# A change to a kernel

A Trainium2 kernel in Tile for eight cores. Each change is traced through the code before it is run; then its result is given, and at the end why.

## The inputs

From the reference program:

~~~python
D_MODEL = 1024
BATCH = 1
SEQ = 1024
DEPTH = 1
D_MIX = D_MODEL
ATTN_HEADS = 8
ATTN_KV_HEADS = 2
ATTN_HEAD_DIM = 64
ATTN_GROUP = ATTN_HEADS // ATTN_KV_HEADS
WINDOW = 128
BLOCK = 128
N_BUCKETS = 32
MAX_DISTANCE = 128
GDN_HEADS = 4
GDN_HEAD_DIM = 128
CONV_K = 5
CHUNK = 64
N_DIR = 2
D_FF = 4 * D_MODEL
EPS = 1e-6
ATTN_Q = ATTN_HEADS * ATTN_HEAD_DIM
ATTN_KV = ATTN_KV_HEADS * ATTN_HEAD_DIM
GDN_W = GDN_HEADS * GDN_HEAD_DIM
D_IN = ATTN_Q + 2 * ATTN_KV + 4 * GDN_W + 2 * N_DIR * GDN_HEADS
SPLIT_POINTS = (ATTN_Q,
                ATTN_Q + ATTN_KV,
                ATTN_Q + 2 * ATTN_KV,
                ATTN_Q + 2 * ATTN_KV + 3 * GDN_W,
                ATTN_Q + 2 * ATTN_KV + 4 * GDN_W,
                ATTN_Q + 2 * ATTN_KV + 4 * GDN_W + N_DIR * GDN_HEADS)
kernel_name = "hymba_swa_gdn_relu2_encoder"
_drawn_inputs = setup_float32
def setup_float32(seed: int = 0) -> dict:
    key = jax.random.key(0)
    ks = jax.random.split(key, 16)
    nrm = lambda k, shape, scale: jax.random.normal(k, shape, dtype=jnp.float32) * scale
    gain = lambda k, shape: 1.0 + 0.02 * jax.random.normal(k, shape, dtype=jnp.float32)
    dt = jnp.exp(jax.random.uniform(ks[7], (DEPTH, N_DIR, GDN_HEADS), minval=math.log(1e-3), maxval=math.log(1e-1)))
    return {
        "x": nrm(ks[0], (BATCH, SEQ, D_MODEL), 1.0),
        "norm_mix_w": gain(ks[1], (DEPTH, D_MODEL)),
        "w_in": nrm(ks[2], (DEPTH, D_MODEL, D_IN), D_MODEL ** -0.5),
        "rel_bias": nrm(ks[3], (N_BUCKETS, ATTN_HEADS), 0.5),
        "attn_sink": nrm(ks[4], (DEPTH, ATTN_HEADS), 1.0),
        "conv_w": nrm(ks[5], (DEPTH, CONV_K, 3 * GDN_W), CONV_K ** -0.5),
        "gdn_a_log": jnp.log(jax.random.uniform(ks[6], (DEPTH, N_DIR, GDN_HEADS), minval=1.0, maxval=16.0)),
        "gdn_dt_bias": dt + jnp.log(-jnp.expm1(-dt)),
        "gdn_norm_w": gain(ks[8], (DEPTH, GDN_HEAD_DIM)),
        "w_out": nrm(ks[9], (DEPTH, D_MIX, D_MODEL), D_MIX ** -0.5),
        "norm_ffn_w": gain(ks[10], (DEPTH, D_MODEL)),
        "w_ffn_in": nrm(ks[11], (DEPTH, D_MODEL, D_FF), D_MODEL ** -0.5),
        "w_ffn_out": nrm(ks[12], (DEPTH, D_FF, D_MODEL), D_FF ** -0.5),
        "norm_final_w": gain(ks[13], (D_MODEL,)),
    }
def setup_float32(seed=0):
    import zlib
    import numpy as np
    out = dict(_drawn_inputs(seed))
    spreads = {}
    factors = {'norm_mix_w': 3.943,
     'attn_sink': 64.0,
     'gdn_norm_w': 6.504,
     'norm_ffn_w': 11.493,
     'norm_final_w': 20.031,
     'rel_bias': 3.047}
    for name, (base, spread) in spreads.items():
        noise = np.random.default_rng([zlib.crc32(name.encode()), seed]).standard_normal(out[name].shape)
        drawn = base * np.exp(spread * noise) if base else spread * noise
        out[name] = __import__('jax').numpy.asarray(drawn.astype(out[name].dtype))
    for name, factor in factors.items():
        out[name] = (out[name] * factor).astype(out[name].dtype)
    return out
def setup_inputs():
    return {k: jnp.asarray(v).astype(jnp.bfloat16) for k, v in setup_float32(0).items()}
~~~

## The kernel

This version passes the check below. Parts that the changes do not touch are left out, as marked.

~~~python
import contextlib
import math
import ml_dtypes
import numpy as np
import concourse.bass as bass
from concourse import mybir
from concourse.libnrt import PhysicalAddress, get_dma_mask_from_physical, logical_to_physical_core_id
BF = mybir.dt.bfloat16
F32 = mybir.dt.float32
ALU = mybir.AluOpType
AF = mybir.ActivationFunctionType
AX = mybir.AxisListType
NEG = -1.0e30
EPS = 1e-6
def input_shard_spec():
    return {}
def _buckets(rel):
    nb, max_exact = 16, 8
    base = np.where(rel > 0, nb, 0)
    n = np.abs(rel)
    lr = np.log(np.maximum(n, 1).astype(np.float32) / np.float32(max_exact)) / np.float32(math.log(128 / max_exact))
    large = np.minimum(max_exact + (lr.astype(np.float32) * np.float32(nb - max_exact)).astype(np.int32), nb - 1)
    return base + np.where(n < max_exact, n, large)
def _tables():
# ... lines 25 to 56 left out
    return bf(ca), bf(cb1), bf(cb2), bf(oh), pm
def _route(arm, rank):
    phys = logical_to_physical_core_id(arm.logical - arm.logical % 8 + rank, arm.node_id_4) % 128
    pa = PhysicalAddress.from_phys(phys)
    return dict(pid=pa.pnc, routing_id=pa.rid, dma_engine_mask=get_dma_mask_from_physical(int(arm) % 128, phys))
def _engines(arm, src_rank, dst_rank):
    ph = [logical_to_physical_core_id(arm.logical - arm.logical % 8 + r, arm.node_id_4) % 128 for r in (src_rank, dst_rank)]
    return bin(get_dma_mask_from_physical(ph[0], ph[1])).count("1")
def kernel(tc, ins, outs):
    nc = tc.nc
    sp, act, dve, pe, pool = nc.sync, nc.scalar, nc.vector, nc.tensor, nc.gpsimd
# ... lines 68 to 73 left out
    hdram = nc.dram_tensor("hankel_rows", [8, 512], BF)
    POOL = [mybir.EngineType.Pool]
# ... lines 76 to 90 left out
    with tc.sbuf_pool(name="sb", bufs=1) as sb, tc.psum_pool(name="ps", bufs=1) as psp:
        def ps(tag="c"):
            return psp.tile([128, 512], F32, name="ps_" + tag, tag=tag, bufs=2)
        def psf():
            return ps("f")
        def t(shape, dt=BF, name=None, tag=None, bufs=1):
            return sb.tile(shape, dt, name=name, tag=tag or name, bufs=bufs)
        def t2(shape, dt=BF, name=None):
            return t(shape, dt, name, "s2", S2)
        def t8(shape, name):
            return t(shape, BF, name, "s8", S8)
        def r4(ap, a=4):
            return ap.rearrange("p (a b) -> p a b", a=a)
        def ch(ap, i):
            return ap[:, i * 128:(i + 1) * 128]
        def fl(ap):
            return ap.rearrange("p a b -> p (a b)")
        def bc(ap, n=128):
            return ap.unsqueeze(2).to_broadcast([128, ap.shape[1], n])
# ... lines 110 to 120 left out
        W = {(hf, li): t([128, 4, 128], name=f"W{hf}_{li}") for hf in range(2) for li in range(5)}
# ... lines 122 to 131 left out
        def load_x(b):
            dst = xh[:, b, :] if b < 4 else x4[:]
            sp.dma_start(out=dst, in_=x_in[bass.ds((b + d_sp * (7 - 2 * b)) * 128, 128), :])
        wq = t8([128, 3, 8, 128], "wqkv")
        def load_wq(j):
            sp.dma_start(out=wq[:, j], in_=w_in[:, :, bass.ds(768 + j * 512 + h_sp * 128, 128)])
        load_x(0)
        ca = t([128, 392], name="ca")
        sp.dma_start(out=ca[:], in_=ca_d[bass.ds(d_sp, 1), :, :].rearrange("o p f -> p (o f)"))
        P_, I_, PERM, JP = ca[:, 0:128], ca[:, 128:256], ca[:, 256:261], ca[:, 264:392]
        nmv = t([8, 128], name="nmv")
        sp.dma_start(out=nmv[:], in_=ins["norm_mix_w"].rearrange("o (k f) -> (o k) f", f=128))
        cwv = t([5, 3, 128], name="cwv")
        sp.dma_start(out=cwv[:], in_=ins["conv_w"][0].rearrange("t (j f) -> t j f", j=3)[:, :, bass.ds(h_sp * 128, 128)])
        load_x(1)
        load_wq(1)
# ... lines 148 to 150 left out
        wab_all = t([128, 8, 16], name="wab_all")
        sp.dma_start(out=wab_all[:], in_=w_in[:, :, 2816:2832])
        gsc = t([128, 24], name="gsc")
        sp.dma_start(out=gsc[:, 0:8], in_=ins["gdn_a_log"][0].rearrange("d h -> (d h)").partition_broadcast(128))
        sp.dma_start(out=gsc[:, 8:16], in_=ins["gdn_dt_bias"][0].rearrange("d h -> (d h)").partition_broadcast(128))
        sp.dma_start(out=gsc[:, 16:24], in_=ins["attn_sink"][0].partition_broadcast(128))
        cb1 = t([128, 1024], name="cb1")
        sp.dma_start(out=cb1[:], in_=cb1_d[:, :])
        load_wq(2)
        load_wq(0)
        cb2 = t([128, 1024], name="cb2")
        sp.dma_start(out=cb2[:], in_=cb2_d[:, :])
        MB = [[cbx[:, 128 + i * 128:256 + i * 128] for i in range(7)] for cbx in (cb1, cb2)]
        oh = t([33, 512], name="oh")
        sp.dma_start(out=oh[:], in_=oh_d[bass.ds(d_sp, 1), :, :].rearrange("o p f -> p (o f)"))
        rb = t([33, 8], name="rb")
        dve.memset(rb[32:33, :], 1.0)
        sp.dma_start(out=rb[0:32, :], in_=ins["rel_bias"][:, :])
        pm = t([128, 1], F32, name="pm")
        sp.dma_start(out=pm[:], in_=pm_d[bass.ds(pid, 1), :, :].rearrange("o p f -> p (o f)"))
        wah = [t8([128, 4, 768], f"wa{i}") for i in range(2)]
        for i in range(2):
            for k in range(4):
                sp.dma_start(out=wah[i][:, k], in_=w_in[:, i * 4 + k, 0:768])
        wz = t8([128, 8, 512], "wz")
        for k in range(8):
            sp.dma_start(out=wz[:, k, :], in_=w_in[:, k, 2304:2816])
        fnv = t([9, 128], name="fnv")
        sp.dma_start(out=fnv[0:8, :], in_=ins["norm_ffn_w"].rearrange("o (k f) -> (o k) f", f=128))
        sp.dma_start(out=fnv[8:9, :], in_=ins["gdn_norm_w"][:, :])
        qkv_o = t([128, 3, 512], name="qkv_o")
        k_r = t([128, 512], name="k_r")
        vq_r = t([128, 2, 512], name="vq_r")
        gs_o = t([128, 8], F32, name="gs_o")
        gs_r = t([128, 8], F32, name="gs_r")
        send = t2([128, 8, 128], name="send")
        recv = t2([128, 8, 128], name="recv")
        es = contextlib.ExitStack()
        cc = es.enter_context(tc.collective(replica_groups=[list(range(8))], shared_outs=[k_r[:], vq_r[:], gs_r[:], recv[:]], sems=4))
        sem_g, sem_k, sem_v, sem_a = cc.sems
        def pair_send(dst, srcs, sem):
            for arm in tc.SwitchCoreId(POOL):
                route = _route(arm, (arm.logical % 8) ^ 1)
                cc.remote_dma(dst, srcs, remote_sem=sem, **route)
                cc.wait_inc(sem, _engines(arm, (arm.logical % 8) ^ 1, arm.logical % 8), acquire=[dst], expected_ns=2500)
        vcol = t([128, 32], F32, name="vcol")
        NMW, NFW, GNW, CW = vcol[:, 0:8], vcol[:, 8:16], vcol[:, 16:17], vcol[:, 17:32]
# ... lines 198 to 204 left out
        def x_stats(b):
            xb = xh[:, b, :] if b < 4 else x4[:]
            jk = t2([128, 1024], name="junk")
            act.activation(jk[:, 0:576], xb[:, 0:576], AF.Square, scale=1.0 / 32, accum_out=ssx[:, b:b + 1])
            dve.scalar_tensor_tensor(out=jk[:, 576:1024], in0=xb[:, 576:1024], scalar=1.0 / 1024, in1=xb[:, 576:1024],
                                     op0=ALU.mult, op1=ALU.mult, accum_out=ssx[:, 5 + b:6 + b])
        def x_rstd(lo, hi):
            dve.tensor_tensor(out=rsx[:, lo:hi], in0=ssx[:, lo:hi], in1=ssx[:, 5 + lo:5 + hi], op=ALU.add)
            act.activation(rsx[:, lo:hi], rsx[:, lo:hi], AF.Ln, bias=epsb[:, 0:1])
            act.activation(rsb[:, lo:hi], rsx[:, lo:hi], AF.Exp, scale=-0.5)
        def x_rows(lo, hi):
            pr = psf()
            n = (hi - lo) * 128
            for b in range(lo, hi):
                pe.matmul(ch(pr, b - lo), rsb[:, b:b + 1].to_broadcast([128, 128]), P_, start=True, stop=True)
            pe.matmul(pr[:, n:n + hi - lo], P_, rsb[:, lo:hi], start=True, stop=True)
            act.copy(rrow[:, 128 + lo * 128:128 + hi * 128], pr[:, 0:n])
            dve.tensor_copy(rct[:, 1 + lo:1 + hi], pr[:, n:n + hi - lo])
        def x_step(b):
            xb = xh[:, b, :] if b < 4 else x4[:]
            pts = []
            for q in range(2):
                pt = ps("ab"[q])
                pts.append(pt)
                for i in range(4):
                    k = q * 4 + i
                    pe.matmul(pt[:, i * 128:(i + 1) * 128], xb[:, k * 128:(k + 1) * 128], P_, start=True, stop=True)
            act.copy(xT[:, 0:4, 128 + b * 128:256 + b * 128], r4(pts[0][:]))
            dve.tensor_copy(xT[:, 4:8, 128 + b * 128:256 + b * 128], r4(pts[1][:]))
        def warm(n, pw=None):
            for _ in range(n):
                pe.matmul((pw or pwm)[:], ones_b[:], ones_b[:].unsqueeze(1).to_broadcast([128, 4, 128]), start=True, stop=True)
        def after(b_, a_):
            tc.add_manual_dep(b_.ins, a_.ins.name, mybir.DependencyInfo(mybir.DependencyClass.NoSync, mybir.DependencyReason.DATA), reason="activation table order")
        def proj(j, c0, c1, pp):
            for k in range(8):
                pe.matmul(pp, wq[:, j, k, :], xT[:, k, 128 + c0:128 + c1], start=(k == 0), stop=(k == 7))
        cdiag = t([128, 3, 5, 128], name="cdiag", tag="s4", bufs=4)
        def make_cdiag(j, eng):
            eng.tensor_tensor(out=cdiag[:, j], in0=I_.unsqueeze(1).to_broadcast([128, 5, 128]),
                              in1=CW[:, j * 5:j * 5 + 5].unsqueeze(2).to_broadcast([128, 5, 128]), op=ALU.mult)
        def conv_mm(j, pp):
            for i, tap in enumerate((0, 1, 2, 3, 4)):
                pe.matmul(pp[:], cdiag[:, j, tap, :], pj[:, j, tap:tap + 512], start=(i == 0), stop=(i == 4))
        def conv_silu(j, pp, split=False):
            th = t([128, 512], F32, name="th", bufs=2)
            for c_ in ((slice(0, 256), slice(256, 512)) if split else (slice(0, 512),)):
                act.activation(th[:, c_], pp[:, c_], AF.Tanh, scale=0.5)
                dve.scalar_tensor_tensor(out=qkv_o[:, j, c_], in0=th[:, c_], scalar=1.0, in1=pp[:, c_], op0=ALU.add, op1=ALU.mult)
        def conv(j, pp):
            conv_mm(j, pp)
            conv_silu(j, pp)
        ngg = [t([128, 4], F32, name=f"ngg{i}") for i in range(2)]
        beta = [t([128, 4], F32, name=f"beta{i}") for i in range(2)]
        UB = [cb1[:, 0:128], cb2[:, 0:128]]
# ... lines 260 to 263 left out
        def split_g(f):
            dve.tensor_scalar(out=gh[f][:], in0=ngg[f][:], scalar1=-1.0, scalar2=None, op0=ALU.mult)
            dve.scalar_tensor_tensor(out=gl[f][:], in0=ngg[f][:], scalar=-1.0, in1=gh[f][:], op0=ALU.mult, op1=ALU.subtract)
# ... lines 267 to 272 left out
        ssk = [t([128, 8], F32, name=f"ssk{i}") for i in range(2)]
        E1 = t([128, 2, 4, 128], F32, name="E1", tag="s4", bufs=4)
        E2 = t([128, 2, 4, 128], F32, name="E2", tag="s4", bufs=4)
        kbvb = t([128, 2, 4, 256], name="kbvb", tag="s4", bufs=4)
        nwu = t([128, 2, 4, 256], name="nwu", tag="s4", bufs=4)
        kd = t2([128, 2, 4, 128], name="kd")
        qkT = t2([128, 2, 4, 128], name="qkT")
        Fm = t2([128, 2, 4, 128], name="Fm")
        RQ = t2([128, 2, 4, 128], name="RQ")
        qe = t2([128, 2, 4, 128], name="qe")
        An = [t([128, 4, 128], name=f"An{i}") for i in range(2)]
        X = [t([128, 4, 128], name=f"X{i}") for i in range(2)]
        XT = [t([128, 4, 128], name=f"XT{i}") for i in range(2)]
# ... lines 286 to 289 left out
        def gate_mm(f):
            pg = psf()
            for lhs, o in ((UB[f], pg[:, 0:4]), (ones_b[:], pg[:, 4:8])):
                pe.matmul(o, lhs, gh[f][:], start=True, stop=False)
                pe.matmul(o, lhs, gl[f][:], start=False, stop=True)
            return pg
        def gate_fin(f, pg):
            dve.tensor_scalar(out=gcn[f][:], in0=pg[:, 0:4], scalar1=-1.0, scalar2=None, op0=ALU.mult)
            dve.tensor_copy(gc[f][:], pg[:, 0:8])
            dve.tensor_tensor(out=ekd[f][:], in0=gc[f][:, 4:8], in1=gc[f][:, 0:4], op=ALU.subtract)
            act.activation(egc[f][:], gc[f][:], AF.Exp)
        def make_G(f):
            pG = ps()
            for i in range(4):
                g_mm(f, i, ch(pG, i), True)
            return pG
        def g_mm(f, i, o, last):
            pe.matmul(o, gh[f][:, i:i + 1].to_broadcast([128, 128]), UB[f], start=True, stop=False)
            pe.matmul(o, gl[f][:, i:i + 1].to_broadcast([128, 128]), UB[f], start=False, stop=last)
        def make_E1(f, pG):
            d1 = t([128, 512], F32, name="dd", tag="th", bufs=2)
            for i in range(4):
                if i % 2 == 0 or f == 1:
                    act.activation(ch(d1, i), ch(pG, i), AF.Relu, bias=gcn[f][:, i:i + 1])
                else:
                    dve.tensor_scalar(out=ch(d1, i), in0=ch(pG, i), scalar1=gcn[f][:, i:i + 1], scalar2=0.0, op0=ALU.add, op1=ALU.max)
            act.activation(fl(E1[:, f, 0:2]), d1[:, 0:256], AF.Exp, scale=-1.0)
            act.activation(fl(E1[:, f, 2:4]), d1[:, 256:512], AF.Exp, scale=-1.0)
            eb = t([128, 512], name="eb", bufs=2)
            act.activation(eb[:], pG[:], AF.Exp)
            ebs[f] = eb
        def make_E2(f, pG):
            act.activation(ekd[f][:], ekd[f][:], AF.Exp)
            d2 = t([128, 512], F32, name="d2", tag="th", bufs=2)
            for i in range(4):
                act.activation(ch(d2, i), ch(pG, i), AF.Relu, bias=gc[f][:, i:i + 1], scale=-1.0)
            act.activation(fl(E2[:, f]), d2[:], AF.Exp, scale=-1.0)
            pool.tensor_tensor(out=E2[:, f], in0=E2[:, f], in1=UB[f].unsqueeze(1).to_broadcast([128, 4, 128]), op=ALU.mult)
        def pre_A1(f, sq):
            pss = ps()
# ... lines 330 to 336 left out
            if f == 0:
                proj(0, 0, 512, ppq[:])
            dve.tensor_scalar(out=ssk[f][:, 0:4], in0=pss[:, 0:4], scalar1=4 * EPS, scalar2=None, op0=ALU.add)
            dve.reciprocal(nbr[f][:], ssk[f][:, 0:4])
            dve.scalar_tensor_tensor(out=nbr[f][:], in0=nbr[f][:], scalar=-1.0, in1=beta[f][:], op0=ALU.mult, op1=ALU.mult)
            for i in range(4):
                dve.scalar_tensor_tensor(out=An[f][:, i, :], in0=ch(pk, i), scalar=nbr[f][:, i:i + 1], in1=E1[:, f, i, :], op0=ALU.mult, op1=ALU.mult)
        def pre_A2(f):
            m1 = t([128, 4, 128], name="m1", bufs=1)
            dve.tensor_tensor(out=m1[:], in0=An[f][:], in1=MB[f][0].unsqueeze(1).to_broadcast([128, 4, 128]), op=ALU.mult)
            px = ps()
            for i in range(4):
                pe.matmul(ch(px, i), I_, I_, start=True, stop=False)
                pe.matmul(ch(px, i), m1[:, i, :], I_, start=False, stop=True)
            dve.tensor_tensor(out=X[f][:], in0=m1[:], in1=I_.unsqueeze(1).to_broadcast([128, 4, 128]), op=ALU.add)
            act.copy(fl(XT[f][:]), px[:])
            dve.tensor_tensor(out=skb[f][:], in0=nbr[f][:], in1=egc[f][:, 0:4], op=ALU.mult)
        def half(ap, b, o):
            return ap.rearrange("p (q two b) -> p q two b", two=2, b=b)[:, :, o, :]
        LV = (2, 4, 8, 16, 32, 64)
        def level_w(f, li):
# ... lines 358 to 364 left out
            if b < 64:
                dst = half(fl(Wt[:]), b, od)
            else:
                dst = fl(Wt[:]).rearrange("p (q b) -> p q b", b=b)
            mk = half(MB[f][li + 1], b, od)
            nq = 64 // b
            dve.tensor_tensor(out=dst.rearrange("p (a q) b -> p a q b", a=4), in0=pw[:, 0:256].rearrange("p (a q b) -> p a q b", a=4, b=b),
                              in1=mk.unsqueeze(1).to_broadcast([128, 4, nq, b]), op=ALU.mult)
        def level_x(f, li):
# ... lines 374 to 381 left out
            xo = half(fl(XT[f][:]), b, od)
            dve.tensor_tensor(out=xo, in0=pz[:, 0:256].rearrange("p (q b) -> p q b", b=b), in1=xo, op=ALU.add)
            if b < 64:
                for i in range(4):
# ... lines 386 to 389 left out
        def k_side(f):
            pk = ps()
            for i in range(4):
                pe.matmul(ch(pk, i), ch(kT[f], i), I_, start=True, stop=True)
            dve.tensor_tensor(out=kbvb[:, f, :, 0:128], in0=r4(pk[:]), in1=bc(skb[f][:]), op=ALU.mult)
            for i in range(4):
                act.activation(kd[:, f, i, :], ch(pk, i), AF.Copy, scale=ekd[f][:, i:i + 1])
        def v_side(f):
            pv = ps()
            for i in range(4):
                pe.matmul(ch(pv, i), ch(vT[f], i), I_, start=True, stop=True)
            for i in range(4):
                act.activation(kbvb[:, f, i, 128:256], ch(pv, i), AF.Copy, scale=rkb[f][:, i:i + 1])
        def q_side(f):
            pq = ps()
            for i in range(4):
                pe.matmul(ch(pq, i), ch(kT[f], i), ch(qT[f], i), start=True, stop=True)
            dve.tensor_tensor(out=qkT[:, f], in0=r4(pq[:]), in1=E2[:, f], op=ALU.mult)
            pool.tensor_tensor(out=fl(qe[:, f]), in0=ebs[f][:], in1=qT[f], op=ALU.mult)
        def q_sq(f):
            sq = t([128, 512], name="sqk", bufs=2)
            pool.tensor_tensor(out=sq[:], in0=qT[f], in1=qT[f], op=ALU.mult)
            pss = ps()
            for i in range(4):
                pe.matmul(pss[:, i:i + 1], ch(sq, i), ones_b[:, 0:1], start=True, stop=True)
            dve.tensor_scalar(out=ssk[f][:, 4:8], in0=pss[:, 0:4], scalar1=4 * EPS, scalar2=None, op0=ALU.add)
        def rscales(f):
            pool.tensor_tensor(out=rkb[f][:], in0=ssk[f][:, 0:4], in1=nhalf[:], op=ALU.pow)
            pool.tensor_tensor(out=rq[f][:], in0=ssk[f][:, 4:8], in1=nhalf[:], op=ALU.pow)
            pool.tensor_tensor(out=rkb[f][:], in0=rkb[f][:], in1=beta[f][:], op=ALU.mult)
            pool.tensor_scalar(out=rkb[f][:], in0=rkb[f][:], scalar1=0.5, scalar2=None, op0=ALU.mult)
            pool.tensor_scalar(out=rq[f][:], in0=rq[f][:], scalar1=128.0 ** -0.5, scalar2=None, op0=ALU.mult)
        def post_T(f):
            for c2 in range(2):
                pn = ps()
                for i in range(2):
                    n = c2 * 2 + i
                    pe.matmul(pn[:, i * 256:(i + 1) * 256], XT[f][:, n, :], kbvb[:, f, n, :], start=True, stop=True)
                dst = nwu[:, f, c2 * 2:c2 * 2 + 2, :]
                if c2 == f:
                    act.copy(dst, r4(pn[:], 2))
                else:
                    dve.tensor_copy(dst, r4(pn[:], 2))
        def post_F(f):
            pf = ps()
            pr = ps()
            order = range(4) if f == 0 else range(3, -1, -1)
            for i in order:
                pe.matmul(ch(pf, i), nwu[:, f, i, 0:128], kd[:, f, i, :], start=True, stop=True)
            for i in order:
                pe.matmul(ch(pr, i), nwu[:, f, i, 0:128], qkT[:, f, i, :], start=True, stop=True)
            act.copy(fl(Fm[:, f]), pf[:])
            dve.tensor_tensor(out=fl(RQ[:, f]), in0=pr[:], in1=fl(qe[:, f]), op=ALU.add)
        S32 = t([128, 128], F32, name="S32")
        scan_state = {"S": None}
        def scan(n):
# ... lines 446 to 448 left out
            if n < 7:
                pe.matmul(pst[:, 0:128], kd[:, f, i, :], nwu[:, f, i, 128:256], start=True, stop=(n == 0))
                if n > 0:
                    pe.matmul(pst[:, 0:128], Fm[:, f, i, :], S_bf[:], start=False, stop=True)
                S_new = t([128, 128], name="S_bf", bufs=3)
                if n == 0:
                    dve.tensor_copy(S_new[:], pst[:, 0:128])
                    dve.tensor_copy(S32[:], pst[:, 0:128])
                else:
                    eg = egc[f][:, 4 + i:5 + i]
                    dve.scalar_tensor_tensor(out=S_new[:], in0=S32[:], scalar=eg, in1=pst[:, 0:128], op0=ALU.mult, op1=ALU.add)
                    dve.scalar_tensor_tensor(out=S32[:], in0=S32[:], scalar=eg, in1=pst[:, 0:128], op0=ALU.mult, op1=ALU.add)
                scan_state["S"] = S_new
            po = pst[:, 128:256]
# ... lines 463 to 465 left out
            slot = 2 * n + d_a if n < 4 else 2 * (7 - n) + 1 - d_a
            dst = send[:, bass.ds(slot, 1), :].rearrange("p o f -> p (o f)")
            act.activation(dst, po[:, 0:128], AF.Copy, scale=rq[f][:, i:i + 1])
        front = tc.manual_schedule(engines={mybir.EngineType.PE, mybir.EngineType.Activation, mybir.EngineType.DVE})
        front.__enter__()
# ... lines 471 to 476 left out
        for b in range(5):
            x_stats(b)
            if b == 0:
                act.copy(vcol[:, 0:8], pv[:, 0:8])
                dve.tensor_copy(CW, pv[:, 8:23])
                pool.tensor_tensor(out=wq[:, 1], in0=wq[:, 1], in1=bc(NMW), op=ALU.mult)
                make_cdiag(1, pool)
                for j in (2, 0):
                    pool.tensor_tensor(out=wq[:, j], in0=wq[:, j], in1=bc(NMW), op=ALU.mult)
                    make_cdiag(j, pool)
            if b == 4:
                x_rstd(0, 5)
# ... lines 489 to 504 left out
        gal = t([128, 4], F32, name="gal")
        for i, e in enumerate((sel, sel2, sel + 8, sel2 + 8)):
            dve.tensor_copy(gal[:, i:i + 1], gsc[:, bass.ds(e, 1)])
        ealog = t([128, 2], F32, name="ealog")
        act.activation(ealog[:], gal[:, 0:2], AF.Exp)
        pw2 = ps("b")
        warm(3, pw2)
# ... lines 512 to 523 left out
        be = t([128, 2, 4], F32, name="be")
        dve.tensor_tensor(out=ga[:], in0=pab3[:, 0:2, :], in1=gal[:, 2:4].unsqueeze(2).to_broadcast([128, 2, 4]), op=ALU.add)
        xw = t([128, 8, 384], name="xw", tag="s6", bufs=2)
        def mk_xw(*ks):
            for k in ks:
                e, hh_ = (pool, h_g) if k > 5 else (dve, h_v)
                e.tensor_scalar(out=xw[:, k, :], in0=xT[:, k, bass.ds(hh_ * 128, 384)], scalar1=NMW[:, k:k + 1], scalar2=None, op0=ALU.mult)
        act.activation(ge[:], ga[:], AF.Abs)
        act.activation(ge[:], ge[:], AF.Exp, scale=-1.0)
        act.activation(ge[:], ge[:], AF.Ln, bias=1.0)
        act.activation(be[:], pab3[:, 2:4, :], AF.Exp, scale=-1.0)
        act.preload_act_table_set("exp_and_others")
        mk_xw(0, 1)
        dve.scalar_tensor_tensor(out=ge[:], in0=ga[:], scalar=0.0, in1=ge[:], op0=ALU.max, op1=ALU.add)
        dve.tensor_scalar(out=ngg[0][:], in0=ge[:, 0], scalar1=ealog[:, 0:1], scalar2=None, op0=ALU.mult)
        split_g(0)
        dve.tensor_scalar(out=gs_o[:, 0:4], in0=ge[:, 1], scalar1=ealog[:, 1:2], scalar2=None, op0=ALU.mult)
        dve.tensor_scalar(out=be[:], in0=be[:], scalar1=1.0, scalar2=None, op0=ALU.add)
        dve.reciprocal(be[:], be[:])
        dve.tensor_copy(gs_o[:, 4:8], be[:, 1])
# ... lines 544 to 550 left out
        B = {}
# ... lines 552 to 562 left out
        act.copy(hv[:], ph[0:8, :])
        sp.dma_start(out=hdram[:, :], in_=hv[:])
        H = t([128, 8, 384], name="H", tag="s6", bufs=2)
        for h in range(8):
            sp.dma_start(out=H[:, h], in_=bass.AP(hdram, h * 512, [[1, 128], [1, 384]]))
        B["H"] = H
        sqk = t([128, 512], name="sqk", bufs=2)
        dve.tensor_tensor(out=sqk[:], in0=qkv_o[:, 1], in1=qkv_o[:, 1], op=ALU.mult)
        mk_xw(5)
# ... lines 572 to 581 left out
        def make_xw():
            dve.tensor_copy(rw[:], rrow[:, bass.ds(h_v * 128, 384)])
            dve.tensor_copy(rwin[:, 0:3], rct[:, bass.ds(h_v, 3)])
            dve.tensor_scalar(out=rwin[:, 3:4], in0=rwin[:, 1:2], scalar1=0.5, scalar2=None, op0=ALU.mult)
# ... lines 586 to 607 left out
        def xown():
            B["xown"] = t2([128, 1024], name="xown")
            pool.tensor_copy(B["xown"][:], xh[:, bass.ds(h_g, 1), :].rearrange("p o f -> p (o f)"))
        def u_z(kk):
            def a():
                if kk == 0:
                    B["pz"] = ps("b")
                for k in (2 * kk, 2 * kk + 1):
                    pe.matmul(B["pz"][:], xw[:, k, 128:256], wz[:, k, :], start=(k == 0), stop=(k == 7))
            def b():
                tz = t2([128, 512], F32, name="tz")
                B["tz"] = act.activation(tz[:], B["pz"][:], AF.Tanh, scale=rwin[:, 3:4])
                sz = t2([128, 512], name="sz")
                B["sz"] = sz
                dve.scalar_tensor_tensor(out=sz[:], in0=tz[:], scalar=1.0, in1=B["pz"][:], op0=ALU.add, op1=ALU.mult)
            units.append((a, b if kk == 3 else None))
        def u_qproj(part):
            def a():
                if part == 0:
                    B["pp"] = psf()
                for k in (2 * part, 2 * part + 1):
                    pe.matmul(B["pp"][:], wq[:, 0, k, :], xT[:, k, 128:640], start=(k == 0), stop=(k == 7))
            def b():
                dve.tensor_tensor(out=pj[:, 0, 2:514], in0=B["pp"][:], in1=rrow[:, 128:640], op=ALU.mult)
            units.append((a, b if part == 3 else None))
        def u_qhalo():
            def a():
                B["pp2"] = psf()
                proj(0, 512, 514, B["pp2"][:, 0:2])
            def b():
                dve.tensor_tensor(out=pj[:, 0, 514:516], in0=B["pp2"][:, 0:2], in1=rrow[:, 640:642], op=ALU.mult)
            units.append((a, b))
        def u_conv(j, part):
            def a():
                if part == 0:
                    B["pc"] = psf()
                for tap in ((0, 1), (2, 3, 4))[part]:
                    pe.matmul(B["pc"][:], cdiag[:, j, tap, :], pj[:, j, tap:tap + 512], start=(tap == 0), stop=(tap == 4))
            def b():
                conv_silu(j, B["pc"])
                pair_send(vq_r[:, 0 if j == 2 else 1], qkv_o[:, j], sem_v)
            units.append((a, b if part == 1 else None))
# ... lines 650 to 652 left out
        nsk = t([128, 8], F32, name="nsk")
        pool.tensor_scalar(out=nsk[:], in0=gsc[:, 16:24], scalar1=-1.0, scalar2=None, op0=ALU.mult)
        def wa(k):
            return wah[k // 4][:, k % 4]
        def u_qa(j, part):
            def a():
                if j == 0 and part == 0:
                    B["pq"] = psf()
                for k in range(part * 4, part * 4 + 4):
                    for g in range(2):
                        hh = g * 4 + j
                        pe.matmul(B["pq"][g * 64:g * 64 + 64, j * 128:(j + 1) * 128], wa(k)[:, hh * 64:(hh + 1) * 64], xw[:, k, 255:127:-1],
                                  start=(k == 0), stop=(k == 7))
            def b():
                dve.scalar_tensor_tensor(out=qa[:], in0=r4(B["pq"][:]), scalar=0.125, in1=rw[:, 255:127:-1].unsqueeze(1).to_broadcast([128, 4, 128]),
                                         op0=ALU.mult, op1=ALU.mult)
            units.append((a, b if (j == 3 and part == 1) else None))
        def u_ka(part):
            def a():
                if part == 0:
                    B["pk"] = psf()
                for k in range(part * 2, part * 2 + 2):
                    pe.matmul(B["pk"][:, 0:384], wa(k)[:, 512:640], xw[:, k, :], start=(k == 0), stop=(k == 7))
            units.append((a, (lambda: dve.tensor_tensor(out=ka[:], in0=B["pk"][:, 0:384], in1=rw[:], op=ALU.mult)) if part == 3 else None))
        def u_va(s, part):
            def a():
                if s == 0 and part == 0:
                    B["pv"] = ps("b")
                for k in range(part * 4, part * 4 + 4):
                    pe.matmul(B["pv"][:, s * 128:(s + 1) * 128], xw[:, k, s * 128:(s + 1) * 128], wa(k)[:, 640:768], start=(k == 0), stop=(k == 7))
            def b():
                for i in range(3):
                    act.activation(va[:, i], B["pv"][:, i * 128:(i + 1) * 128].rearrange("p (g f) -> p g f", g=2), AF.Copy, scale=rwin[:, i:i + 1])
            units.append((a, b if s == 2 and part == 1 else None))
        mneg = t([128, 8], F32, name="mneg")
        den = t([128, 8], F32, name="den")
        esk = t([128, 8], F32, name="esk")
        heads = {}
        def S_score(h):
            g, j = h // 4, h % 4
            pS = ps("ffbcfcfc"[h])
            pe.matmul(pS[:, 0:384], qa[g * 64:g * 64 + 64, j, :], ka[g * 64:g * 64 + 64, :], start=True, stop=True)
            Sn = t([128, 384], F32, name="Sn", tag="th", bufs=2)
            dve.tensor_tensor_reduce(out=Sn[:], in0=pS[:, 0:384], in1=B["H"][:, h, :], scale=-1.0, scalar=nsk[:, h:h + 1], op0=ALU.add, op1=ALU.min, accum_out=mneg[:, h:h + 1])
            heads[h] = [pS, Sn, None]
        def S_exp(h):
            P = t([128, 384], name="P", bufs=3)
            B["exp"] = act.activation(P[:], heads[h][1][:], AF.Exp, scale=-1.0, bias=mneg[:, h:h + 1], accum_out=den[:, h:h + 1])
            heads[h][2] = P
        def S_tr(h):
            pt, _, P = heads[h]
            for s_ in range(3):
                pe.matmul(ch(pt, s_), ch(P, s_), I_, start=True, stop=True)
            if h % 2 == 0:
                act.copy(B["pT"][:, h, 0:384], pt[:, 0:384])
            else:
                dve.tensor_copy(B["pT"][:, h, 0:384], pt[:, 0:384])
        hs = [0]
        def HS():
            n = hs[0]
            hs[0] += 1
            if 0 <= n - 1 < 8:
                S_exp(n - 1)
            if 0 <= n < 8:
                S_score(n)
            if 0 <= n - 1 < 8:
                S_tr(n - 1)
        def u_esk(g):
            hs = slice(g * 4, g * 4 + 4)
            dve.tensor_tensor(out=esk[:, hs], in0=gsc[:, 16 + g * 4:20 + g * 4], in1=mneg[:, hs], op=ALU.add)
            B["esk"] = act.activation(esk[:, hs], esk[:, hs], AF.Exp)
            dve.tensor_tensor(out=den[:, hs], in0=den[:, hs], in1=esk[:, hs], op=ALU.add)
            dve.reciprocal(den[:, hs], den[:, hs])
        def u_pv(g):
            pO = ps("b")
            for j in range(4):
                for s_ in range(3):
                    pe.matmul(pO[:, j * 64:(j + 1) * 64], ch(B["pT"][:, g * 4 + j], s_), va[:, s_, g, :], start=(s_ == 0), stop=(s_ == 2))
            hs = slice(g * 4, g * 4 + 4)
            dve.tensor_tensor(out=B["mix"][:, g * 256:(g + 1) * 256].rearrange("p (j f) -> p j f", f=64),
                              in0=pO[:, 0:256].rearrange("p (j f) -> p j f", f=64), in1=den[:, hs].unsqueeze(2).to_broadcast([128, 4, 64]), op=ALU.mult)
        def u_mixT():
            cell = {}
            def a():
                pt = ps("b")
                cell["p"] = pt
                for i in range(4):
                    pe.matmul(ch(pt, i), ch(B["mix"], i), JP, start=True, stop=True)
            def b():
                act.copy(fl(B["mixT"][:, 0:4, :]), cell["p"][:])
            units.append((a, b))
        wo = [t8([128, 4, 1024], f"wo{i}") for i in range(2)]
        def res_x(q):
            ph = psf()
            B["ph%d" % q] = ph
            for i in range(4):
                d = q * 4 + i
                pe.matmul(ch(ph, i), B["xown"][:, d * 128:(d + 1) * 128], I_, start=(i == 0), stop=False)
        def res_mix(ds, half_):
            for d in ds:
                for f in range(4):
                    last = half_ == 1 and f == 3 and d % 4 == 3
                    pe.matmul(ch(B["ph%d" % (d // 4)], d % 4), wo[half_][:, f, d * 128:(d + 1) * 128], B["mixT"][:, half_ * 4 + f, :], start=False, stop=last)
        for i in range(2):
            for k in range(4):
                for q in range(2):
                    sp.dma_start(out=wo[i][:, k, q * 512:(q + 1) * 512], in_=w_out[:, i * 4 + k, q * 512:(q + 1) * 512])
        w1 = []
        def load_w1(i):
            w1.append(t8([128, 8, 512], f"w1_{i}"))
            for k in range(8):
                sp.dma_start(out=w1[i][:, k], in_=w1_in[:, k, i * 512:(i + 1) * 512])
        w2 = []
        def load_w2(i):
            w2.append(t8([128, 8, 512], f"w2_{i}"))
            if i < 4:
                for k in range(8):
                    sp.dma_start(out=w2[i][:, k], in_=w2_in[:, i * 8 + k, 0:512])
            else:
                q, kk = (i - 4) // 2, (i % 2) * 16
                w2v = w2[i][:].rearrange("p k (two n) -> p (k two) n", two=2)
                for k in range(0, 16, 2):
                    sp.dma_start(out=w2v[:, k:k + 2], in_=w2_in[:, kk + k:kk + k + 2, 512 + q * 256:768 + q * 256])
        for p_ in range(2):
            u_conv(2, p_)
# ... lines 778 to 790 left out
        def sides2(f):
            q_sq(f)
            rscales(f)
            v_side(f)
            q_side(f)
# ... lines 796 to 802 left out
        def lev(f, li):
            level_w(f, li)
            level_x(f, li)
        make_xw()
        lev(0, 0)
        sqr = t([128, 512], name="sqk", bufs=2)
        dve.tensor_tensor(out=sqr[:], in0=k_r[:], in1=k_r[:], op=ALU.mult)
        pre_A1(1, sqr)
# ... lines 811 to 829 left out
        F(9)
        dve.tensor_scalar(out=H[:, :, 0:128], in0=H[:, :, 0:128], scalar1=pm[:, 0:1], scalar2=None, op0=ALU.add)
        post_F(0)
        k_side(1)
# ... lines 834 to 841 left out
        B["pT"] = t8([128, 8, 512], "pT")
        B["mix"] = t2([128, 512], name="mix")
        for n in range(4, 8):
            scan(n)
        cc.remote_dma_broadcast_einops(recv[:], send[:], remote_sem=sem_a, rearrange="R p S f -> S p R f")
        cc.wait_inc(sem_a, 16, acquire=[recv[:]], expected_ns=2500)
        es.close()
        for n in range(5):
# ... lines 850 to 865 left out
        for i in range(4):
            pe.matmul(pw3[:, 0:384], ones_b[:], heads[7][2][:], start=True, stop=True)
        B["mixT"] = mixT = t2([128, 8, 128], name="mixT")
        pfv = ps()
        pe.matmul(pfv[:, 0:9], fnv[:, :], I_[0:9, 0:9], start=True, stop=True)
# ... lines 871 to 877 left out
        rv = recv[:].rearrange("p (h d) f -> p h d f", d=2)
        og = t2([128, 4, 128], name="og")
        dve.tensor_tensor(out=og[:], in0=rv[:, :, 0, :], in1=rv[:, :, 1, :], op=ALU.add)
        so = t([128, 4], F32, name="so")
        jo = t2([128, 512], F32, name="jo")
        for h in range(4):
            if h == 3:
                act.activation(ch(jo, h), og[:, h, :], AF.Square, accum_out=so[:, h:h + 1])
            else:
                dve.scalar_tensor_tensor(out=ch(jo, h), in0=og[:, h, :], scalar=1.0, in1=og[:, h, :], op0=ALU.mult, op1=ALU.mult, accum_out=so[:, h:h + 1])
        osz = t2([128, 4, 128], name="osz")
        pool.tensor_scalar(out=B["sz"][:], in0=B["sz"][:], scalar1=rwin[:, 3:4], scalar2=None, op0=ALU.mult)
        pool.tensor_tensor(out=osz[:], in0=og[:], in1=r4(B["sz"][:]), op=ALU.mult)
        act.activation(so[:], so[:], AF.Ln, bias=epsb[:, 0:1], scale=1.0 / 128)
        act.activation(so[:], so[:], AF.Exp, scale=-0.5)
        mixg = t2([128, 4, 128], name="mixg")
        pt = ps()
        tail = tc.manual_schedule(engines={mybir.EngineType.PE})
        tail.__enter__()
        res_x(0)
        res_x(1)
        res_mix(range(0, 4), 0)
        for hf in range(2):
            for i in (hf * 2, hf * 2 + 1):
                dve.tensor_scalar(out=mixg[:, i, :], in0=osz[:, i, :], scalar1=so[:, i:i + 1], scalar2=None, op0=ALU.mult)
                pe.matmul(ch(pt, i), mixg[:, i, :], P_, start=True, stop=True)
            res_mix(range(4 + 2 * hf, 6 + 2 * hf), 0)
            dst, src = fl(mixT[:, 4 + hf * 2:6 + hf * 2, :]), pt[:, hf * 256:hf * 256 + 256]
            if hf == 0:
                act.activation(dst, src, AF.Copy, scale=GNW[:, 0:1])
            else:
                dve.tensor_scalar(out=dst, in0=src, scalar1=GNW[:, 0:1], scalar2=None, op0=ALU.mult)
        hTn = t2([128, 8, 128], name="hTn")
        hTf = t2([128, 8, 128], name="hTf")
        res_mix(range(0, 8), 1)
        tail.__exit__(None, None, None)
        for q in range(2):
            ph = B["ph%d" % q]
            if q == 0:
                dve.tensor_tensor(out=hTn[:, 0:4, :], in0=r4(ph[:]), in1=bc(NFW[:, 0:4]), op=ALU.mult)
            else:
                for i in (2, 3):
                    act.activation(hTn[:, 4 + i, :], ch(ph, i), AF.Copy, scale=NFW[:, 4 + i:5 + i])
                dve.tensor_tensor(out=hTn[:, 4:6, :], in0=r4(ph[:])[:, 0:2], in1=bc(NFW[:, 4:6]), op=ALU.mult)
        for q in range(2):
            act.copy(fl(hTf[:, q * 4:q * 4 + 4, :]), B["ph%d" % q][:])
        every = t([128, 8, 1024], name="every", tag="s16")
        nfb = t2([128, 1024], name="nfb")
        sp.dma_start(out=nfb[:], in_=ins["norm_final_w"][:].partition_broadcast(128))
        mine = t2([128, 1024], name="mine")
        u = t8([128, 32, 128], "u")
        hres = t([128, 1024], F32, name="hres", tag="s4", bufs=4)
        sh = t([128, 4], F32, name="sh")
        for m in range(8):
            pu = ps("ab"[m % 2])
            for i in range(4):
                for k in range(8):
                    pe.matmul(ch(pu, i), w1[m][:, k, i * 128:(i + 1) * 128], hTn[:, k, :], start=(k == 0), stop=(k == 7))
            rl = t2([128, 512], F32, name="rl")
            act.activation(rl[:], pu[:], AF.Relu)
            dve.tensor_tensor(out=fl(u[:, m * 4:m * 4 + 4, :]), in0=rl[:], in1=pu[:], op=ALU.mult)
            if m == 0:
                for q in range(2):
                    pr = psf()
                    for i in range(4):
                        pe.matmul(ch(pr, i), hTf[:, q * 4 + i, :], I_, start=True, stop=True)
                    act.copy(hres[:, q * 512:(q + 1) * 512], pr[:])
                    jh = t2([128, 512], F32, name="jh")
                    act.activation(jh[:], pr[:], AF.Square, accum_out=sh[:, q:q + 1])
                dve.tensor_tensor(out=sh[:, 2:3], in0=sh[:, 0:1], in1=sh[:, 1:2], op=ALU.add)
                dve.tensor_scalar(out=sh[:, 2:3], in0=sh[:, 2:3], scalar1=1.0 / 1024, scalar2=EPS, op0=ALU.mult, op1=ALU.add)
                dve.reciprocal(sh[:, 3:4], sh[:, 2:3])
            load_w2(m)
        y = t([128, 1024], F32, name="y", tag="s4", bufs=4)
        sy = t([128, 4], F32, name="sy")
        def w2t(q, k):
            if q == 0:
                return [w2[k // 8][:, k % 8, :]]
            v = [w2[4 + 2 * p + k // 16][:].rearrange("p k (two n) -> p (k two) n", two=2)[:, k % 16, :] for p in range(2)]
            return [v[0], v[1][:, 0:128]] if q == 1 else [v[1][:, 128:256]]
        groups = [slice(0, 512), slice(512, 896), slice(896, 1024)]
        for q, c_ in enumerate(groups):
            py = ps()
            n = c_.stop - c_.start
            for k in range(32):
                o = 0
                for wt in w2t(q, k):
                    w_ = wt.shape[-1]
                    pe.matmul(py[:, o:o + w_], u[:, k, :], wt, start=(k == 0 and o == 0), stop=(k == 31 and o + w_ == n))
                    o += w_
            dve.scalar_tensor_tensor(out=y[:, c_], in0=py[:, 0:n], scalar=sh[:, 3:4], in1=hres[:, c_], op0=ALU.mult, op1=ALU.add)
            jh = t2([128, 512], F32, name="jh")
            act.activation(jh[:, 0:n], y[:, c_], AF.Square, scale=1.0 / 32, accum_out=sy[:, q:q + 1])
            if q == 1:
                dve.tensor_scalar(out=sy[:, 3:4], in0=sy[:, 0:1], scalar1=sy[:, 1:2], scalar2=EPS, op0=ALU.add, op1=ALU.add)
            (dve if q == 2 else pool).tensor_tensor(out=y[:, c_], in0=y[:, c_], in1=nfb[:, c_], op=ALU.mult)
        act.activation(sy[:, 2:3], sy[:, 2:3], AF.Ln, bias=sy[:, 3:4])
        act.activation(sy[:, 2:3], sy[:, 2:3], AF.Exp, scale=-0.5)
        act.activation(mine[:, 0:384], y[:, 0:384], AF.Copy, scale=sy[:, 2:3])
        dve.tensor_scalar(out=mine[:, 384:1024], in0=y[:, 384:1024], scalar1=sy[:, 2:3], scalar2=None, op0=ALU.mult)
        ov = outs[0][0].rearrange("(b p) f -> p b f", p=128)
        def store(ranks):
            with tc.If(pid == 0):
                for r in ranks:
                    nb = r // 2 if r % 2 == 0 else 7 - r // 2
                    sp.dma_start(out=ov[:, nb, :], in_=mine[:] if r == 0 else every[:, r, :])
        parts = [(1,), (2, 3), (4, 5, 6, 7)]
        store((0,))
        with tc.collective(replica_groups=[list(range(8))], shared_outs=[every[:]], sems=3) as cc2:
            for arm in tc.SwitchCoreId(POOL):
                me = arm.logical % 8
                if me != 0:
                    i = [me in rs for rs in parts].index(True)
                    cc2.remote_dma(every[:, me, :], mine[:], remote_sem=cc2.sems[i], **_route(arm, 0))
                else:
                    cc2.wait_entry_barrier(synchronizes=[every[:]])
                    for i, rs in enumerate(parts):
                        cc2.wait_inc(cc2.sems[i], sum(_engines(arm, r, 0) for r in rs), acquire=[every[:, rs[0]:rs[-1] + 1, :]])
        for rs in parts:
            store(rs)
~~~

## The check

Each version is built for the chip and then run in the instruction-level simulator with its race detector on. The run must end, and the outputs must be finite and agree with the reference within bounds. A version can fail by a data race, a semaphore race, a deadlock, NaN or inf, wrong values, a read of memory that it has not written, or a refusal by the build. The simulator fills memory that was never written with NaN and refuses most reads of bytes that still belong to an earlier tile. Tile gives a tile its slot at its first write; tiles of one tag take their slots in the order in which the code first writes them, while other ready work may be reordered; a deadlock over slots is found when the kernel is built.

## Change 1, to the kernel above

~~~diff
--- before.py
+++ after.py
@@ -921,10 +921,12 @@
                 dve.tensor_tensor(out=hTn[:, 4:6, :], in0=r4(ph[:])[:, 0:2], in1=bc(NFW[:, 4:6]), op=ALU.mult)
         for q in range(2):
             act.copy(fl(hTf[:, q * 4:q * 4 + 4, :]), B["ph%d" % q][:])
-        every = t([128, 8, 1024], name="every", tag="s16")
+        every = t([128, 8, 1028], name="every", tag="s16")
+        pool.memset(every[:], 0.0)
         nfb = t2([128, 1024], name="nfb")
         sp.dma_start(out=nfb[:], in_=ins["norm_final_w"][:].partition_broadcast(128))
-        mine = t2([128, 1024], name="mine")
+        mine = t([128, 1028], name="mine", tag="s4", bufs=4)
+        fin = t2([128, 1024], name="fin")
         u = t8([128, 32, 128], "u")
         hres = t([128, 1024], F32, name="hres", tag="s4", bufs=4)
         sh = t([128, 4], F32, name="sh")
@@ -955,43 +957,51 @@
                 return [w2[k // 8][:, k % 8, :]]
             v = [w2[4 + 2 * p + k // 16][:].rearrange("p k (two n) -> p (k two) n", two=2)[:, k % 16, :] for p in range(2)]
             return [v[0], v[1][:, 0:128]] if q == 1 else [v[1][:, 128:256]]
-        groups = [slice(0, 512), slice(512, 896), slice(896, 1024)]
-        for q, c_ in enumerate(groups):
-            py = ps()
-            n = c_.stop - c_.start
-            for k in range(32):
-                o = 0
-                for wt in w2t(q, k):
-                    w_ = wt.shape[-1]
-                    pe.matmul(py[:, o:o + w_], u[:, k, :], wt, start=(k == 0 and o == 0), stop=(k == 31 and o + w_ == n))
-                    o += w_
-            dve.scalar_tensor_tensor(out=y[:, c_], in0=py[:, 0:n], scalar=sh[:, 3:4], in1=hres[:, c_], op0=ALU.mult, op1=ALU.add)
-            jh = t2([128, 512], F32, name="jh")
-            act.activation(jh[:, 0:n], y[:, c_], AF.Square, scale=1.0 / 32, accum_out=sy[:, q:q + 1])
-            if q == 1:
-                dve.tensor_scalar(out=sy[:, 3:4], in0=sy[:, 0:1], scalar1=sy[:, 1:2], scalar2=EPS, op0=ALU.add, op1=ALU.add)
-            (dve if q == 2 else pool).tensor_tensor(out=y[:, c_], in0=y[:, c_], in1=nfb[:, c_], op=ALU.mult)
-        act.activation(sy[:, 2:3], sy[:, 2:3], AF.Ln, bias=sy[:, 3:4])
-        act.activation(sy[:, 2:3], sy[:, 2:3], AF.Exp, scale=-0.5)
-        act.activation(mine[:, 0:384], y[:, 0:384], AF.Copy, scale=sy[:, 2:3])
-        dve.tensor_scalar(out=mine[:, 384:1024], in0=y[:, 384:1024], scalar1=sy[:, 2:3], scalar2=None, op0=ALU.mult)
+        parts = [(1,), (2, 3), (4, 5, 6, 7)]
+        with tc.collective(replica_groups=[list(range(8))], shared_outs=[every[:]], sems=5) as cc2:
+            def gather(c_, sem_of, on_root):
+                for arm in tc.SwitchCoreId(POOL):
+                    me = arm.logical % 8
+                    if me != 0:
+                        cc2.remote_dma(every[:, me, c_], mine[:, c_], remote_sem=sem_of(me), **_route(arm, 0))
+                    else:
+                        on_root(arm)
+            def arrived(arm, sem, rs, c_):
+                cc2.wait_inc(sem, sum(_engines(arm, r, 0) for r in rs), acquire=[every[:, rs[0]:rs[-1] + 1, c_]])
+            groups = [slice(0, 512), slice(512, 896), slice(896, 1024)]
+            others = tuple(range(1, 8))
+            last = slice(896, 1026)
+            for q, c_ in enumerate(groups):
+                py = ps()
+                n = c_.stop - c_.start
+                for k in range(32):
+                    o = 0
+                    for wt in w2t(q, k):
+                        w_ = wt.shape[-1]
+                        pe.matmul(py[:, o:o + w_], u[:, k, :], wt, start=(k == 0 and o == 0), stop=(k == 31 and o + w_ == n))
+                        o += w_
+                dve.scalar_tensor_tensor(out=y[:, c_], in0=py[:, 0:n], scalar=sh[:, 3:4], in1=hres[:, c_], op0=ALU.mult, op1=ALU.add)
+                jh = t2([128, 512], F32, name="jh")
+                act.activation(jh[:, 0:n], y[:, c_], AF.Square, scale=1.0 / 32, accum_out=sy[:, q:q + 1])
+                if q == 1:
+                    dve.tensor_scalar(out=sy[:, 3:4], in0=sy[:, 0:1], scalar1=sy[:, 1:2], scalar2=EPS, op0=ALU.add, op1=ALU.add)
+                dve.tensor_tensor(out=mine[:, c_], in0=y[:, c_], in1=nfb[:, c_], op=ALU.mult)
+                if q == 0:
+                    gather(c_, lambda me: cc2.sems[0], lambda arm: cc2.wait_entry_barrier(synchronizes=[every[:]]))
+                elif q == 1:
+                    gather(c_, lambda me: cc2.sems[1], lambda arm: arrived(arm, cc2.sems[0], others, groups[0]))
+            act.activation(sy[:, 2:3], sy[:, 2:3], AF.Ln, bias=sy[:, 3:4])
+            act.activation(mine[:, 1024:1026].bitcast(F32), sy[:, 2:3], AF.Exp, scale=-0.5)
+            def last_root(arm):
+                arrived(arm, cc2.sems[1], others, groups[1])
+                for i, rs in enumerate(parts):
+                    arrived(arm, cc2.sems[2 + i], rs, last)
+            gather(last, lambda me: cc2.sems[2 + [me in rs for rs in parts].index(True)], last_root)
         ov = outs[0][0].rearrange("(b p) f -> p b f", p=128)
-        def store(ranks):
+        for r in range(8):
+            src = mine if r == 0 else every[:, r, :]
+            dst = fin[:] if r == 0 else every[:, r, 0:1024]
+            dve.tensor_scalar(out=dst, in0=src[:, 0:1024], scalar1=src[:, 1024:1026].bitcast(F32), scalar2=None, op0=ALU.mult)
+            nb = r // 2 if r % 2 == 0 else 7 - r // 2
             with tc.If(pid == 0):
-                for r in ranks:
-                    nb = r // 2 if r % 2 == 0 else 7 - r // 2
-                    sp.dma_start(out=ov[:, nb, :], in_=mine[:] if r == 0 else every[:, r, :])
-        parts = [(1,), (2, 3), (4, 5, 6, 7)]
-        store((0,))
-        with tc.collective(replica_groups=[list(range(8))], shared_outs=[every[:]], sems=3) as cc2:
-            for arm in tc.SwitchCoreId(POOL):
-                me = arm.logical % 8
-                if me != 0:
-                    i = [me in rs for rs in parts].index(True)
-                    cc2.remote_dma(every[:, me, :], mine[:], remote_sem=cc2.sems[i], **_route(arm, 0))
-                else:
-                    cc2.wait_entry_barrier(synchronizes=[every[:]])
-                    for i, rs in enumerate(parts):
-                        cc2.wait_inc(cc2.sems[i], sum(_engines(arm, r, 0) for r in rs), acquire=[every[:, rs[0]:rs[-1] + 1, :]])
-        for rs in parts:
-            store(rs)
+                sp.dma_start(out=ov[:, nb, :], in_=dst)
~~~

### Trace

1. The diff, hunk by hunk.
 - `every` grows from 1024 to 1028 columns (tag `s16`) and gains `pool.memset(every[:], 0.0)`.
 - `mine` becomes `[128, 1028]` in tag `s4`, bufs 4. `fin` is new in tag `s2`.
 - The collective moves ahead of the output groups, with `sems=5` instead of 3. `gather` and `arrived` are new.
 - The `nfb` product goes on DVE into `mine[:, c_]`.
 - Three gathers send columns 0:512, 512:896 and 896:1026.
 - The final Exp writes `mine[:, 1024:1026].bitcast(F32)`.
 - Eight DVE scalings and eight `tc.If` stores replace `store`.

2. Slots of `s4`. First writes come in the order `pj`, `cdiag`, `E1`, `E2`, `kbvb`, `nwu`, `hres` (m = 0), `y` (q = 0), then `mine` (q = 0, after `y`). The early `t(...)` call for `mine` takes no slot. The largest tile is `E1`, 2·4·128·4 = 4096 bytes, and `mine` needs 2056, so the slot size stays. Could `mine` wait on a slot whose holder needs `mine`? `nwu`, `kbvb`, `E1`, `E2`, `cdiag` and `pj` have their printed reads in the conv, pre, side, post and scan parts or in `make_E2`, all before the tail. At the end only `hres`, `y` and `mine` are live: three of four. No cycle.

3. Slots of `s2`. `fin` is first written after the last `jh`, in the final loop, and is 2048 bytes, as the old `mine` was. No later `s2` tile exists, and `nfb` has been read for the last time at q = 2. That closes it.

4. Space. `every` goes from 16384 to 16448 bytes, 64 more per partition. The other holders of `s16` and the values of `S2` and `S8` are in left-out lines, so the total cannot be formed. The growth is small.

5. Does the memset race with the peers' writes into core 0's `every`? It is written on Pool before `tc.collective(... shared_outs=[every[:]] ...)` is entered, and it is an ordinary tracked access to the tile that the collective hands out. On core 0 the first arm calls `cc2.wait_entry_barrier(synchronizes=[every[:]])`. A sender's first `remote_dma` must be held until the destination is handed over, a protocol the earlier version relied on for the slot's previous tenant. The memset becomes the access that precedes the handover. Nothing printed puts a local write of `every` between entry and the waits.

6. Semaphore counts. At q = 0 ranks 1 to 7 each send one DMA on `sems[0]`. Core 0 waits in the q = 1 block for the sum of `_engines(arm, r, 0)` over `others`, all seven. At q = 1 the senders use `sems[1]`, and core 0 waits for the same sum in `last_root`. For the last slice rank 1 uses `sems[2]`, ranks 2 and 3 `sems[3]`, ranks 4 to 7 `sems[4]`; the loop waits on those with i = 0, 1, 2. Can a later transfer satisfy an earlier wait? The three slices use disjoint semaphores, each with one wait for its full total. The Trainium skill's page on DMA warns that in-flight DMAs sharing a semaphore can let a partial wait pass; here only the full count is awaited, so every sharer must have finished.

7. Does the acquired area cover what is read? For r = 1 the acquires cover 0:512 (`groups[0]`), 512:896 (`groups[1]`) and 896:1026 (`last`); for r = 7 likewise, through `rs` (4, 5, 6, 7). DVE reads `src[:, 0:1024]` and `src[:, 1024:1026]`. Columns 1026:1028 are never sent or read, beyond the memset. No gap.

8. Sources of the sends. `mine[:, 0:512]` is written by DVE before gather 0, 512:896 before gather 1, 896:1024 by DVE at q = 2, and 1024:1026 by ACT's Exp before the last gather. Every sent byte has a writer under the name `mine`, and no slice is rewritten after its send. DVE's `fin` only reads `mine`. Cleared.

9. Could core 0's Pool block on work it should do itself? Previously Pool did the `nfb` product for q = 0 and 1; now it is `dve.tensor_tensor`. So core 0's Pool stall on `sems[0]` in the q = 1 block holds back no producer of `mine`. The peers' sends depend on their own compute and on core 0's handover, which precedes that wait. No circular wait follows.

10. Cores 1 to 7 also run the eight scalings. Their `every` receives no data; who wrote it? The memset wrote all 8·1028 columns, so DVE multiplies 0 by an fp32 zero scalar. Without it these reads would be of bytes that `every` has not written, which the check refuses; with it they are finite.

11. Operands. `every[:, r, 1024:1026]` begins at byte r·2056 + 2048 within the row; 2056 is a multiple of 4, so r = 0, 3 and 7 all give 4-byte-aligned fp32. `mine` begins at 2048. The fp32 view is `[128, 1]`, a legal pointer scalar. The in-place `dst` is the same columns as `in0`, not a shifted overlap; the Trainium skill's VectorE page reports wrong results for partial overlap, where the second port writes elements still to be read, and an exact overlap reads each element before its own write. The scalar's columns lie outside 0:1024.

12. A suspicion: the fp32 rstd travels as two bf16 halves, and a low half may spell a bf16 NaN (exponent bits all one, about one in 256). Does anything compute on it as bf16? The only readers are the DMA, a byte move with equal dtypes on both sides, and the bitcast scalar. No arithmetic sees the halves. Whether a check inspects DMA bytes as bf16 is not shown; that stays a residual risk.

13. Values. `sy[:, 3:4]` still holds the first two partial sums plus EPS, and the Ln takes it as bias, so rstd is unchanged. The result is now bf16(y·nfb), then times rstd, rounded again: one extra rounding of about 2^-9 relative. The earlier version kept y·nfb in fp32. With y of order a hundred and `nfb` near 20, bf16 range is no concern.

14. Stores. For r = 0 `nb` is 0, r = 3 gives 6, r = 4 gives 2, r = 7 gives 4: the old mapping. Each store reads `dst` after DVE's write to it, a tracked dependency, under `pid == 0`, so only core 0 writes. The removed `store((0,))` carried no wait that others used.

15. PSUM. `py` still rotates in tag `c` with start at k = 0, o = 0 and stop at the end; the q loop's matmuls are merely inside the collective, as the earlier collective also enclosed compute.

16. Weighing. No certain fault emerged. The riskiest new access is the memset of `every` against remote writes, closed by its position before the collective with `every` as `shared_outs`. Residual risks are the rstd halves seen as bf16, the 64 extra bytes, and the extra rounding. The forecast is that it passes.

Verdict before the run: it passes the check (chance of passing: 71 in 100).

### Result

The version produced NaN or inf.

~~~text
concourse.bass_interp.WorkerFailure: Worker process crashed during simulation: 2 (exit code 1)
Worker 2 raised bass_rust.NonfiniteError: mine_5706 has 2 nan elements, 0.01201923076923077%
~~~

## Trying a fix

Step 12 found it. On worker 2, 2 elements are 0.01201923076923077% of 16640 = 128·130, the send of `mine[:, 896:1026]`. Columns 1024:1026 hold fp32 rstd as bf16 halves, and two low halves spell NaN. The repair sends a rounded bf16 value plus its bf16 remainder.

~~~diff
--- before.py
+++ after.py
@@ -992,5 +992,7 @@
                     gather(c_, lambda me: cc2.sems[1], lambda arm: arrived(arm, cc2.sems[0], others, groups[0]))
             act.activation(sy[:, 2:3], sy[:, 2:3], AF.Ln, bias=sy[:, 3:4])
-            act.activation(mine[:, 1024:1026].bitcast(F32), sy[:, 2:3], AF.Exp, scale=-0.5)
+            act.activation(sy[:, 2:3], sy[:, 2:3], AF.Exp, scale=-0.5)
+            dve.tensor_copy(mine[:, 1024:1025], sy[:, 2:3])
+            dve.tensor_tensor(out=mine[:, 1025:1026], in0=sy[:, 2:3], in1=mine[:, 1024:1025], op=ALU.subtract)
             def last_root(arm):
                 arrived(arm, cc2.sems[1], others, groups[1])
@@ -1002,5 +1004,6 @@
             src = mine if r == 0 else every[:, r, :]
             dst = fin[:] if r == 0 else every[:, r, 0:1024]
-            dve.tensor_scalar(out=dst, in0=src[:, 0:1024], scalar1=src[:, 1024:1026].bitcast(F32), scalar2=None, op0=ALU.mult)
+            dve.tensor_tensor(out=den[:, r:r + 1], in0=src[:, 1024:1025], in1=src[:, 1025:1026], op=ALU.add)
+            dve.tensor_scalar(out=dst, in0=src[:, 0:1024], scalar1=den[:, r:r + 1], scalar2=None, op0=ALU.mult)
             nb = r // 2 if r % 2 == 0 else 7 - r // 2
             with tc.If(pid == 0):
~~~

Both sent columns are now ordinary finite bf16 numbers, and their fp32 sum restores rstd to about 2^-17 relative. The sum goes to `den`, whose attention use is over, so no space is added. Slices, semaphores and counts stay. On cores 1 to 7 the sums of the zeroed `every` are 0. What remains is a fault in the final stores or the gather that the early stop hid, and the extra rounding of `mine`; both look small. Chance of passing: 84 in 100.

The patched version passed the check.

The run confirms that with finite values in columns 1024 and 1025 the check passes, while the products in 896:1024 are sent as before; the patched version was not run on a chip. The patch removes the reported non-finite operand and keeps the three gathers. It does so only for the simulator's test: moving the fp32 bytes under bf16 and reading them back as fp32 is no fault in a plain byte copy, so the patch removes no fault that a chip is expected to meet. It gives up the exact fp32 rstd for a sum good to about 2^-17, and adds DVE operations. Reusing `den` was not tested alone. No other printed line uses `bitcast`.

## Why change 1 failed

The deciding rule, from the message, is that a sent operand is tested for non-finite values in its own dtype. Before the change `mine` held only scaled bf16 results, and rstd stayed on its core as fp32 in `sy`.

Only the checker objects, and a chip is expected to move the bytes unchanged: the Trainium skill's DMA page makes a copy a memcpy and a cast only when dtypes differ, and both sides are bf16 here (not run).

The trace in hindsight. Step 12 found the exact place: "a low half may spell a bf16 NaN (exponent bits all one, about one in 256)". It then excused it with "The only readers are the DMA, a byte move", and left open whether a check inspects DMA bytes as bf16, although the check forbids NaN in general. It also did not multiply: 128 partitions on seven senders are 896 low halves, so about 3.5 non-finite ones are expected and a clean run is unlikely. Step 16 ranked it as a residual risk behind the memset.

Steps 6 and 9 are also wrong in mechanism: `cc2.wait_inc` without `block_collective=True` executes nothing and does not itself stall Pool; later accesses to the acquired buffers wait. Their conclusions on counts and on the absence of a cycle are unaffected.

The extra rounding of step 13 is real but was not the reported fault; the patched version keeps it for all 1024 columns and passes.

To carry over. When a change packs fp32 values into a bf16 tile through `bitcast` and moves them under the bf16 dtype, count how many halves would read as NaN or inf, since this simulator tests the operands of a DMA as well.
